# A change to a kernel

A Trainium2 kernel in raw Bass. Each change is traced through the code before it is run; then its result is given, and at the end why.

## The inputs

From the reference program:

~~~python
D_MODEL = 1024
BATCH = 1
SEQ = 256
DEPTH = 2
N_MIXERS = 4
HEAD_DIM = 64
N_HEADS = D_MODEL // HEAD_DIM
ROT_DIM = HEAD_DIM // 4
ROPE_THETA = 500000.0
Q_BLOCK = 128
DIL_CONFIGS = ((128, 1), (512, 4), (2048, 16))
N_HEADS_DIL = 8
DIL_GROUP_WIDTH = N_HEADS_DIL * HEAD_DIM
DIL_IN_WIDTH = len(DIL_CONFIGS) * 3 * DIL_GROUP_WIDTH
IDX_HEADS = 8
IDX_DIM = 64
TOPK_TOKENS = 256
DSA_IN_WIDTH = 3 * D_MODEL + IDX_HEADS * IDX_DIM + IDX_DIM + IDX_HEADS
MOBA_BLOCK = 256
MOBA_TOPK = 3
MOBA_Q_CHUNK = 32
D_FF = 4 * D_MODEL
PLE_DIM = 256
EPS = 1e-6
GRID_W = 64
CTX_LEN = 256
ROPE_THETA_2 = 10000.0
N_MOD = 6
MLA_HEADS = 8
MLA_NOPE = 64
MLA_ROPE = 32
MLA_V = 64
MLA_Q_RANK = 384
MLA_KV_RANK = 256
POOL_WINDOWS = (2, 4, 8, 16)
POOL_WIDTH = 512
POOL_GROUP = POOL_WIDTH // len(POOL_WINDOWS)
MIX0_IN = MLA_Q_RANK + MLA_KV_RANK + MLA_ROPE + POOL_WIDTH
MIX0_OUT = MLA_HEADS * MLA_V + POOL_WIDTH
GQA_HEADS = 8
GQA_KV_HEADS = 2
GQA_HEAD_DIM = 128
D_FF_2 = 2816
CONV_W = 3
def setup_inputs(seed=0):
    out = dict(first_inputs(seed))
    for name, value in second_inputs(seed + 1).items():
        if name != "x":
            out[name + "_2"] = value
    return out
def setup_inputs(seed=0):
    import zlib
    import numpy as np
    out = dict(_drawn_inputs(seed))
    spreads = {}
    factors = {'g_ple': 7.303,
     'ctx_2': 2.94,
     'b_mod_2': 2.848,
     'mla_g_q_2': 8.0,
     'mla_g_kv_2': 8.0,
     'pool_scale_2': 6.97,
     'gqa_g_q_2': 8.0,
     'gqa_g_k_2': 8.0,
     'ffn_conv_b_2': 8.0}
    for name, (base, spread) in spreads.items():
        noise = np.random.default_rng([zlib.crc32(name.encode()), seed]).standard_normal(out[name].shape)
        drawn = base * np.exp(spread * noise) if base else spread * noise
        out[name] = __import__('jax').numpy.asarray(drawn.astype(out[name].dtype))
    for name, factor in factors.items():
        out[name] = (out[name] * factor).astype(out[name].dtype)
    return out
~~~

## The kernel

This version passes the check below. Parts that the changes do not touch are left out, as marked.

~~~python
from contextlib import ExitStack
import concourse.bass as bass
import numpy as np
from concourse import mybir
F32 = mybir.dt.float32
F32R = mybir.dt.float32r
I32 = mybir.dt.int32
ALU = mybir.AluOpType
ACT = mybir.ActivationFunctionType
AX = mybir.AxisListType
P = 128
D = 1024
S = 256
T2 = 2 * S
KD = D // P
# ... lines 16 to 29 left out
SPLIT = 3
# ... lines 31 to 86 left out
    def after(self, family, key=None):
# ... lines 88 to 95 left out
def build(nc, A, out, noted, dry_stop=None):
    C = Counting(noted)
    with ExitStack() as ctx:
        for f in FAMILIES:
            C.sems[f] = ctx.enter_context(nc.semaphore(f))
# ... lines 101 to 104 left out
        def sb(name, shape, dt=F32):
            return ctx.enter_context(nc.sbuf_tensor(name, shape, dt))
# ... lines 107 to 123 left out
        cos1, sin1 = cossin[:, 0, :], cossin[:, 1, :]
# ... lines 125 to 130 left out
        cc = sb("cc", [P, KD, 2])
# ... lines 132 to 135 left out
        ps = ctx.enter_context(nc.psum_tensor("ps", [P, 8, 512], F32))
        def arena(name, shape, off, dt=F32):
            n = int(np.prod(shape[1:])) * 4
            assert off + n <= 65536, (name, off + n)
            return nc.alloc_sbuf_tensor_at(name, shape, dt, offset=HH0 + off)
        K = 1024
        rows = arena("rows", [P, 4, P], 62 * K)
# ... lines 143 to 149 stand in the diff
        sbt = arena("sbt", [P, 2, 384], 24 * K)
        sbe = arena("sbe", [P, 2, 384], 27 * K)
        sbl = arena("sbl", [P, 3, 384], 30 * K)
        sbf = arena("sbf", [P, 3, 384], 35 * K)
        sba = arena("sba", [P, 4, 384], 40 * K)
        o2 = arena("o2", [P, 2, 8, S], 46 * K, F32R)
        qk2 = arena("qk2", [P, 24, S], 0)
# ... lines 157 to 188 left out
        def mod_weights(m):
            n = m["slot"]
            return idle_half[:, 2 + 4 * n:6 + 4 * n, S:T2] if n < 3 else modw[:, n - 3, :, :]
        def mod_sum(st, a):
            if st["i"] < 5:
                return y[:, 4 * a:4 * a + 4, S:T2]
            if st["i"] == 9:
                return last_sums[a][:, :, :]
            return work[:, :, :, :].rearrange("p a b c -> p (a b) c") if a else sq[:, :, :].rearrange("p a (b c) -> p (a b) c", b=2)
# ... lines 198 to 200 left out
        phases = []
        def linear(name, W, nk, cols, T, kind, mode="T", m=P, xin=("u", 0), kmax=8, tok0=0, k0=0, split=True, last=None):
            job = dict(kind="linear", name=name, evac=kind, T=T, mode=mode, m=m, x=xin, tok0=tok0, groups=[])
            for g, (c0, nc_) in enumerate(cols):
# ... lines 205 to 208 left out
                for kn in sizes:
                    ck = dict(job=job, g=g, k=a, kn=kn, C=nc_, src=W[(k0 + a) * P:(k0 + a + kn) * P, c0:c0 + nc_],
# ... lines 211 to 220 left out
        def pairs(c0, n, w=256):
# ... lines 222 to 306 left out
        def jobs_at(name):
            return min((c["r"] for c in chunks if c["job"]["name"] == name), default=len(chunks))
        def unbroken(p, q):
# ... lines 310 to 312 left out
            if "stick_qk" in (p["name"], q["name"]):
                return False
            return all(o["kind"] == "linear" and "stat" not in o and o["evac"] != "gate" for o in between)
# ... lines 316 to 325 stand in the diff
            room = share.get(job["name"], 0)
            if (job.get("stat") or job["name"] == "stick_qk") and ck["g"] + 1 == len(job["groups"]):
# ... lines 328 to 353 stand in the diff
                        place += 1
                    mod_place[place] = st
                    free_at = place
        assert not todo or dry_stop is not None
# ... lines 358 to 404 left out
        gi = 0
# ... lines 406 to 418 left out
        def tail(p, g):
            return bool(p.get("stat")) and g + 1 == len(p["groups"])
        def tail_square(p, j):
            return sq[:, 1, j * S:(j + 1) * S] if p["T"] == S else sq[:, j, :]
        VREADS = {"qk1", "gate", "relu2", "y", "gated", "gated2", "conv", "poolw"}
        group_sem = {}
        for p in phases:
            if p["kind"] == "linear":
                for g in p["groups"]:
# ... lines 428 to 436 stand in the diff
            return [], [s + 2, s + SPLIT] if p["name"] in ("dil_out", "pool_w") else [s + SPLIT]
# ... lines 438 to 466 left out
        latent_bank = next((p["groups"][0][0]["gi"] % 2 * 2 for p in phases if p.get("name") == "uv"), 0)
        entry_i = next((p["i"] for p in phases if p["kind"] == "entry"), None)
# ... lines 469 to 513 left out
        def acc(g, T, cols=None):
            if g["job"]["evac"] == "qk1":
                return ps[:, g["gi"] % 2, :].rearrange("p (j c) -> p j c", j=2)
            b = (g["gi"] % 2) * 2
# ... lines 518 to 525 stand in the diff
                for pair in range(4):
                    for q in range(2):
# ... lines 528 to 585 left out
        def at(family, key=None):
            return C.sems[family], C.after(family, key)
# ... lines 588 to 592 left out
        def _(sp):
            with nc.allow_non_contiguous_dma(reason="small"):
                sp.dma_start(squares[:, 0:2, :], A["const_squares"][:, 0:2 * P].rearrange("p (j c) -> p j c", j=2)).then_inc(loaded["ident"], 16)
                for c in chunks:
                    r = c["r"]
                    for m in mod_dma.get(r, ()):
# ... lines 599 to 602 left out
                        for unit in range(2):
                            c0 = (m["c"] + unit) * 512
# ... lines 605 to 639 left out
        def _(pe):
            def up(family, key=None):
                return C.sems[family], C.raised("tensor", family, key)
# ... lines 643 to 673 left out
                    pe.wait_ge(*at(group_sem[c["gi"] - 2], ("group", c["gi"] - 2)))
# ... lines 675 to 688 left out
            pending = []
# ... lines 690 to 731 left out
                    pe.wait_ge(*at(group_sem[c["gi"] - 2 + t], ("group", c["gi"] - 2 + t)))
# ... lines 733 to 793 left out
            def linear_pe(p):
                T = p["T"]
                idle(p.get("idle", 0))
                for g, grp in enumerate(p["groups"]):
                    for c in grp:
# ... lines 799 to 801 left out
                            pe.wait_ge(*at(group_sem[c["gi"] - 2], ("group", c["gi"] - 2)))
# ... lines 803 to 805 left out
                        if p["mode"] == "T":
# ... lines 807 to 816 left out
                            for n, ((j, c0, m), k) in enumerate(steps):
# ... lines 818 to 821 left out
                                st, en = c["first"] and k == ks[0], c["last"] and k == ks[-1]
# ... lines 823 to 861 left out
                        step = context_step(p, g, grp.index(c))
# ... lines 863 to 880 left out
                        if p["name"] == "stick_v" and g == 1:
# ... lines 882 to 888 left out
                            for q in () if c["first"] else (2, 3, 0, 1):
                                if q == 0:
                                    pe.wait_ge(*at("rstd_ready", 1))
# ... lines 892 to 894 left out
                    if p["name"] == "stick_qk" and g == 0:
                        pe.wait_ge(loaded["more_rows"], 16 * 5)
                        pe.wait_ge(*at("turned_copied", ("ctx", 1)))
# ... lines 898 to 909 left out
                    if p["name"] == "dil_qk0" and g == 2:
                        pe.wait_ge(*at("turned_copied", (p["sums"], "root")))
                    swap_pending()
                    if rotation(p, g):
                        pending.append((p, g))
                if p["i"] + 1 == final_i:
# ... lines 916 to 921 stand in the diff
                        last = mm(ps[:, 4, 0:T], ones, tail_square(p, j), False, j == 1)
# ... lines 923 to 942 left out
            def ple_pe(p, half):
# ... lines 944 to 948 left out
                pe.wait_ge(*at(group_sem[c["gi"] - before], ("group", c["gi"] - before)))
                s = c["s"] % SPLIT
                for g in embedding_banks(p)[2 * half:2 * half + 2]:
                    for j in range(2):
                        o = ps[:, g, j * S:(j + 1) * S]
                        for k in range(2):
                            c0 = k * D + (2 * g + j) * P
# ... lines 956 to 975 left out
            def mod_products(r):
                st = mod_place.get(r)
                if st is None:
                    return
                pe.wait_ge(*at("mod_taken", ("set", st["i"])))
# ... lines 981 to 983 left out
                last.then_inc(*up("mod_added", st["i"]))
            def mod_turn(r):
                st = mod_place.get(r)
                if st is None:
                    return
                pe.wait_ge(*at("mod_rows", st["i"]))
                for j in range(4):
                    last = pe.transpose(ps[:, 6, j * P:(j + 1) * P], modrow[:, j * P:(j + 1) * P], ident)
                last.then_inc(*up("mod_turned", st["i"]))
            def context_turned(q):
                if q == 2:
                    pe.wait_ge(loaded["ctx"], 16)
                for k in (2 * q, 2 * q + 1):
# ... lines 997 to 1015 stand in the diff
                    for sem, value in ended(i):
# ... lines 1017 to 1041 left out
                elif kind == "stick":
# ... lines 1043 to 1055 left out
                    pe.wait_ge(*at("group_read_s", ("group", phases[i - 1]["groups"][0][0]["gi"])))
# ... lines 1057 to 1062 left out
                elif kind == "softmax":
                    units = softmax_units(p["what"])
                    wide = p["what"] == "dil"
                    bank_w = 384 if wide else 512
# ... lines 1067 to 1072 stand in the diff
                                pe.wait_ge(*at("max_ready", (i, n - 2)))
                            if not wide and n >= 4:
                                pe.wait_ge(*at("weights_exp", (i, n - 4)))
                        for j, (_, rhs, col) in enumerate(us[0]["prod"]):
                            width = rhs.shape[-1]
                            c0 = 0
                            while c0 < width:
# ... lines 1080 to 1145 left out
                    ahead = dict(mla=2, dil=1, gqa=4)[p["what"]]
                    for m in range(ahead):
                        if p["what"] == "mla" and m == 1:
                            pool_pe(phases[i - 1])
                            second = phases[i - 2]["groups"][1][0]["gi"]
                            pe.wait_ge(*at(group_sem[second], ("group", second)))
                        scores(m)
                    if wide:
                        pe.wait_ge(*at("mod_kept", 3))
                        last_values(0, 3)
                    q = phases[i + 1]
                    before_turn = dict(dil={7: (0,)}, mla={15: (5,)}, gqa={})[p["what"]]
                    behind_turn = dict(dil={7: (1,)}, mla={15: (6,)}, gqa={14: (0,), 15: (2,)})[p["what"]]
                    behind_attend = dict(dil={}, mla={13: (4,), 14: (7,)}, gqa={13: (1,), 14: (3, 4)})[p["what"]]
                    def banks_left():
                        for n in range(N - 4, N):
                            if wide and n % 2 * 2 == q["groups"][0][0]["gi"] % 2 * 2 and n >= N - 2:
                                pe.wait_ge(*at("max_ready", (i, n)))
                            if not wide and score_bank(p["what"], n) // 2 == q["groups"][0][0]["gi"] % 2:
# ... lines 1165 to 1186 left out
        def _(act):
            def up(family, key=None):
                return C.sems[family], C.raised("scalar", family, key)
            def own():
                return C.sems[C.last["scalar"][0]], C.last["scalar"][1]
            def split_high(s):
                if s >= len(splits):
                    return
                c = splits[s]
                n = c["kn"] * c["C"]
                act.wait_ge(landed[c["r"] % RAW], 16 * (c["r"] // RAW + 1))
                if s >= SPLIT:
                    act.wait_ge(*at("weights_used", s - SPLIT))
                act.wait_ge(*own())
                nc.scalar.activation(whi[:, s % SPLIT, 0:n], raw[:, c["r"] % RAW, 0:n], ACT.Copy).then_inc(
                    *up("weights_high", s))
# ... lines 1203 to 1218 left out
                nc.scalar.activation(small[:, 48:50], ps[:, 5, 0:2 * P].rearrange("p (t c) -> p t c", t=2)[:, :, 0], ACT.Copy).then_inc(
                    *up("turned_copied", (i, "root")))
# ... lines 1221 to 1229 stand in the diff
                nc.scalar.activation(silu[:, 0, :], vec[:, ROW["c_2"]:ROW["c_2"] + 8], ACT.Exp, scale=-1.0).then_inc(
                    *up("scalar_step"))
# ... lines 1232 to 1234 left out
            pending = []
            heads = [0]
            def head_rstd_pending():
                while pending:
# ... lines 1239 to 1245 left out
                    nc.scalar.activation(dst, dst, ACT.Exp, scale=-0.5).then_inc(*up("rstd_ready", ("head", n)))
# ... lines 1247 to 1394 left out
            def evac(p, grp):
# ... lines 1396 to 1415 left out
                elif kind == "v":
                    nt = T // P
                    C_ = c["C"]
# ... lines 1419 to 1424 left out
                    if name in ("stick_v", "stick_w") or name.startswith("dil_v"):
                        c0 = dict(stick_v=g * 512, stick_w=768)[name] if name.startswith("stick") else int(name[-1]) * 512 + g * C_
# ... lines 1427 to 1509 left out
            def mod_rows(r):
                st = mod_place.get(r)
# ... lines 1512 to 1554 left out
            for p in phases:
                kind, i = p["kind"], p["i"]
                early, late = late_splits(p)
# ... lines 1558 to 1565 left out
                if kind == "init":
# ... lines 1567 to 1576 left out
                    act.dma_start(xin[:, 2:4, :], A["ctx_2"][0].rearrange("(t p) d -> p t d", p=P)).then_inc(loaded["ctx"], 16)
# ... lines 1578 to 1586 left out
                    split_high(1)
                    for g in range(4):
                        if g >= 2:
                            act.wait_ge(*at("stat_summed", (1, g - 2)))
                        act.wait_ge(*own())
                        act.wait_ge(*at("normed", ("x", g)))
# ... lines 1593 to 1602 stand in the diff
                    act.wait_ge(*own())
                    nc.scalar.activation(rstd[:, 0:S], lnv[:, 0:S], ACT.Exp, scale=-0.5).then_inc(*up("rstd_ready", 1))
# ... lines 1605 to 1639 left out
                elif kind == "linear":
                    if "sums" in p:
                        rstd_of(p["sums"], S)
# ... lines 1643 to 1649 stand in the diff
                            root_columns(p["sums"])
                        if p.get("stat") and grp[0]["g"] >= 1:
# ... lines 1652 to 1659 left out
                        for c in grp[:-1]:
                            if c["s"]:
                                split_high(c["s"] + SPLIT)
# ... lines 1663 to 1684 stand in the diff
                        latent_behind(p, grp[0]["g"])
                        if p["name"].startswith("ff_out") and grp[0]["g"] == 2:
# ... lines 1687 to 1716 left out
                elif kind == "scale":
                    gate = phases[i - 1]
# ... lines 1719 to 1733 left out
                elif kind == "stick":
                    values = phases[i - 1]["groups"][0]
# ... lines 1736 to 1749 left out
                elif kind == "softmax":
                    units = softmax_units(p["what"])
                    N = len(units)
                    def exp_(u):
# ... lines 1754 to 1756 left out
                        W = u["W"]
# ... lines 1758 to 1766 left out
                    def copy_(u):
                        n = u["n"]
                        W = u["W"]
# ... lines 1770 to 1796 left out
                    step, lag = (2, 1) if p["what"] == "mla" else (1, 3)
                    for u in units[0:step]:
                        exp_(u)
                        if p["what"] == "mla":
                            pool_high(i, u["n"])
                    for n in range(0, N, step):
                        for u in units[n + step:n + 2 * step]:
                            exp_(u)
                        if p["what"] == "mla" and n < 4:
# ... lines 1806 to 1813 stand in the diff
                            high_(units[n - lag])
                    for u in units[N - lag:]:
# ... lines 1816 to 1828 left out
        def _(dve):
            def up(family, key=None):
                return C.sems[family], C.raised("vector", family, key)
            def own():
                return C.sems[C.last["vector"][0]], C.last["vector"][1]
            def split_low(s):
                if s >= len(splits):
                    return
                c = splits[s]
                n = c["kn"] * c["C"]
                dve.wait_ge(*at("weights_high", s))
                dve.wait_ge(*own())
                nc.vector.tensor_tensor(wlo[:, s % SPLIT, 0:n], raw[:, c["r"] % RAW, 0:n], whi[:, s % SPLIT, 0:n].bitcast(F32), ALU.subtract).then_inc(
                    *up("weights_low", s))
# ... lines 1843 to 1958 left out
            def pool_low(t):
# ... lines 1960 to 1962 left out
                nc.vector.scalar_tensor_tensor(ul[:, 4 + t, :], ps[:, 4 + t, :], sc, uh[:, 4 + t, :].bitcast(F32), ALU.mult, ALU.subtract).then_inc(
                    *up("group_read_v", ("pool", t)))
                C.note("group_read_v", ("group", pool_group))
            def first_half_added(p, g):
                l, which = p["mod"]
                for k in (2 * g, 2 * g + 1):
                    for s_, sl in segs(p["T"]):
                        dve.wait_ge(*own())
                        nc.vector.scalar_tensor_tensor(h[:, k, sl], y[:, k, sl], mod_at(l, which, k, s_), h[:, k, sl], ALU.mult, ALU.add).then_inc(
                            *up("vector_step"))
            def angles():
                dve.wait_ge(loaded["pos"], 16)
                dve.wait_ge(loaded["freq"], 16)
                dve.wait_ge(*own())
                nc.vector.tensor_copy(ang[:, :], posi[:, :]).then_inc(*up("vector_step"))
                dve.wait_ge(*own())
                nc.vector.tensor_scalar(ang[:, :], ang[:, :], freq[:, 0:1], None, ALU.mult).then_inc(*up("vector_step"))
                magic = 12582912.0
                c1 = 6.28125
# ... lines 1982 to 1988 stand in the diff
                    dve.wait_ge(*own())
                    nc.vector.tensor_scalar(y[:, 0, 0:S], y[:, 0, 0:S], magic, magic, ALU.add, ALU.subtract).then_inc(
                        *up("vector_step"))
                    dve.wait_ge(*own())
                    nc.vector.scalar_tensor_tensor(t, y[:, 0, 0:S], -c1, ang[:, :], ALU.mult, ALU.add).then_inc(
                        *up("vector_step"))
                    dve.wait_ge(*own())
                    nc.vector.scalar_tensor_tensor(t, y[:, 0, 0:S], -c2, t, ALU.mult, ALU.add).then_inc(
                        *up("vector_step"))
                    dve.wait_ge(*own())
                    nc.vector.scalar_tensor_tensor(t, y[:, 0, 0:S], -c3, t, ALU.mult, ALU.add).then_inc(
                        *up("vector_step"))
                    dve.wait_ge(*own())
                    nc.vector.tensor_scalar(t, t, off * 2 * np.pi, 3.1415925, ALU.add, ALU.min).then_inc(
                        *up("vector_step"))
                    dve.wait_ge(*own())
                    nc.vector.tensor_scalar(t, t, -3.1415925, None, ALU.max).then_inc(*up("normed", "angles"))
            def conditioning():
                dve.wait_ge(*at("weights_exp", "cond"))
                dve.wait_ge(*own())
                nc.vector.tensor_scalar(silu[:, :, :], silu[:, :, :], 1.0, None, ALU.add).then_inc(*up("vector_step"))
                dve.wait_ge(*own())
                nc.vector.reciprocal(silu[:, :, :], silu[:, :, :]).then_inc(*up("vector_step"))
                gain_q = vec[:, ROW["gqa_g_q"]:ROW["gqa_g_q"] + 1]
                dve.wait_ge(*own())
                nc.vector.tensor_scalar(gain_q, gain_q, P ** -0.5, None, ALU.mult).then_inc(*up("vector_step"))
                for n, name in enumerate(("c_2", "c_ctx_2")):
                    dve.wait_ge(*own())
                    nc.vector.tensor_tensor(cc[:, :, n], vec[:, ROW[name]:ROW[name] + 8], silu[:, n, :], ALU.mult).then_inc(
                        *up("vector_step"))
            pending = []
# ... lines 2020 to 2040 left out
            def rotate_pending():
                while pending:
                    q, g = pending.pop()
                    tile = rotation(q, g)[0]
                    if turned_ahead:
                        turned_ahead.pop()
                    else:
                        turn_pairs(q, g)
                    if q["evac"] in ("qg", "kg"):
                        t, rs = ((tile, y[:, swaps[0] % 2, :].rearrange("p (t c) -> p t c", t=2)) if q["evac"] == "qg"
                                 else (kg[:, :, :], y[:, 2:4, :]))
                        dve.wait_ge(*at("rstd_ready", ("head", swaps[0])))
                        dve.wait_ge(*own())
                        nc.vector.tensor_tensor(t, t, rs, ALU.mult).then_inc(*up("rotated", swaps[0]))
                    swaps[0] += 1
# ... lines 2056 to 2079 left out
            def fold_squares(p, g):
                T = p["T"]
                pair = [sq[:, g % 2, j * S:(j + 1) * S] if T == S else sq[:, j, :] for j in range(2)]
                total = rstd[:, 0:T]
                dve.wait_ge(*at("stat_squares", (p["i"], g)))
                if g >= 1:
                    dve.wait_ge(*own())
                    nc.vector.tensor_tensor(total, total, pair[0], ALU.add).then_inc(*up("vector_step"))
                dve.wait_ge(*own())
                nc.vector.tensor_tensor(total, pair[0] if g == 0 else total, pair[1], ALU.add).then_inc(
                    *up("squares_folded", (p["i"], g)))
# ... lines 2091 to 2143 left out
            def mod_keep(r):
                st = mod_place.get(r)
                if st is None:
                    return
                l, c0, c1, nv = st["l"], st["c0"], st["c1"], len(st["vecs"])
# ... lines 2149 to 2151 left out
                dve.wait_ge(*at("mod_turned", st["i"]))
                for s_ in range(nv):
                    dve.wait_ge(*own())
                    nc.vector.tensor_tensor(dst[:, :, :, s_], sums[:, :, :, s_, 0], base, ALU.add).then_inc(*up("mod_kept", st["i"]))
                for which in (1, 4):
                    if c0 <= 2 * which < c1:
                        scales = modc[:, l, 8 * which:8 * which + 8, 0:nv]
# ... lines 2159 to 2177 stand in the diff
                b = hd % 3
                dve.wait_ge(*at("weights_exp", (stick_i, hd)))
# ... lines 2180 to 2182 left out
                nc.vector.scalar_tensor_tensor(sbf[:, b, :], ps[:, 2 + hd % 4, 0:384], 0.0, sbl[:, b, :], ALU.max, ALU.add).then_inc(
# ... lines 2184 to 2186 left out
                nc.vector.tensor_tensor(f, f, past2, ALU.mult).then_inc(*up("fail_ready", (stick_i, hd)))
            def stick_mask(hd):
# ... lines 2189 to 2191 left out
                nc.vector.scalar_tensor_tensor(a, a, 1.0, past2, ALU.min, ALU.mult).then_inc(*up("masked", (stick_i, hd)))
# ... lines 2193 to 2197 left out
            def stick_scaled(p, g):
# ... lines 2199 to 2201 left out
                nc.vector.scalar_tensor_tensor(
                    (k1 if g % 2 else q1)[:, g // 2 * 2:g // 2 * 2 + 2, :], acc(c, S), 1.0 if g % 2 else HD ** -0.5, root_wide(2), ALU.mult, ALU.mult).then_inc(
# ... lines 2204 to 2222 left out
            for p in phases:
                kind, i = p["kind"], p["i"]
                early, late = late_splits(p)
# ... lines 2226 to 2290 left out
                elif kind in ("join", "scale"):
# ... lines 2292 to 2303 left out
                    def residual_low(k):
                        dve.wait_ge(*at("operand_high", (i, k)))
                        dve.wait_ge(*own())
                        nc.vector.scalar_tensor_tensor(ul[:, k, 0:S], h[:, k, 0:S], gain(p, k, "pre"), uh[:, k, 0:S].bitcast(F32), ALU.mult, ALU.subtract).then_inc(
                            *up("operand_low", (i, k)))
                    if kind == "join":
                        dve.wait_ge(*at("rstd_ready", i - 1))
# ... lines 2311 to 2325 left out
                elif kind == "linear":
                    if p["name"] == "stick_qk":
                        stick_projections(p)
                    for grp in p["groups"] if p["name"] not in ("stick_qk", "stick_w", "dil_w") else ():
                        if p["mode"] == "V":
# ... lines 2331 to 2354 stand in the diff
                        if p["name"] == "dil_qk0" and g == 1:
                            dve.wait_ge(*at("rstd_ready", p["sums"]))
                            for turn in (cos1, sin1):
                                dve.wait_ge(*own())
                                nc.vector.tensor_tensor(turn, turn, rstd[:, 0:S], ALU.mult).then_inc(*up("vector_step"))
                        if p["evac"] == "gate":
# ... lines 2361 to 2403 left out
                elif kind == "softmax":
                    units = softmax_units(p["what"])
                    N = len(units)
                    def max_(u):
# ... lines 2408 to 2411 left out
                        if u["mask"] is not None:
# ... lines 2413 to 2418 left out
                            nc.vector.tensor_tensor_reduce(
                                thirds(pr[:, n % 4, 0:W]), ps[:, bank:bank + 2, 0:384] if t > 1 else ps[:, bank, 0:384],
                                thirds(masks[:, u["mask"]:u["mask"] + W]),
                                -u["scale"], -NEG, ALU.add, ALU.min, accum_out=small[:, b:b + 1]).then_inc(*up("max_ready", (i, n)))
                        else:
                            dve.wait_ge(*own())
                            nc.vector.tensor_reduce(small[:, b:b + 1], ps[:, score_bank(p["what"], n), 0:W], AX.X, ALU.max, negate=True).then_inc(*up("max_ready", (i, n)))
                    def norm_(u):
# ... lines 2427 to 2431 left out
                        nc.vector.tensor_scalar(pr[:, n % 4, 0:W], pr[:, n % 4, 0:W], small[:, 12 + b:13 + b], None, ALU.mult).then_inc(
                            *up("weights_normed", (i, n)))
                    def low_(u):
                        t0 = u["col"] - u["q"] * P
                        dve.wait_ge(*at("operand_high", (i, u["pair"])))
                        dve.wait_ge(*own())
                        nc.vector.tensor_tensor(ul[:, u["opair"], t0:t0 + S], ps[:, 6 + u["pair"] % 2, 0:S], uh[:, u["opair"], t0:t0 + S].bitcast(F32), ALU.subtract).then_inc(
# ... lines 2439 to 2445 stand in the diff
                        for u in units[0:step]:
                            norm_(u)
                            pool_low(u["n"])
                    turned_first = lambda n: p["what"] == "dil" and n % 4 == 1
                    for n in range(0, N, step):
                        for u in units[n + step:n + 2 * step] if not turned_first(n) else ():
# ... lines 2452 to 2459 stand in the diff
                            pool_low(2 + n // 2)
                        if turned_first(n):
                            max_(units[n + 1])
                        if step == 1 and n >= lag and units[n - lag]["ends"]:
                            low_(units[n - lag])
                    for u in units[N - lag:]:
                        if u["ends"]:
                            low_(u)
                elif kind == "final":
                    dve.wait_ge(*at("rstd_ready", i - 1))
                    dve.wait_ge(*at("turned", (i, 7)))
                    for t in range(2):
                        dve.wait_ge(*own())
                        nc.vector.tensor_scalar(xin[:, t, 512:1024], ps[:, output_bank(t, 1), :], small[:, 50 + t:51 + t], None, ALU.mult).then_inc(
# ... lines 2474 to 2494 left out
~~~

## The check

Each version is built for the chip and then run in the instruction-level simulator with its race detector on. The run must end, and the outputs must be finite and agree with the reference within bounds. A version can fail by a data race, a semaphore race, a deadlock, NaN or inf, wrong values, a read of memory that it has not written, or a refusal by the build. The simulator fills memory that was never written with NaN and refuses most reads of bytes that still belong to an earlier tile.

## Change 1, to the kernel above

~~~diff
--- before.py
+++ after.py
@@ -143,7 +143,6 @@
         xin = arena("xin", [P, 4, D], 46 * K)
         posi = arena("posi", [P, S], 40 * K, I32)
         ang = arena("ang", [P, S], 41 * K)
-        turns = arena("turns", [P, 2, S], 42 * K)
         q1 = arena("q1", [P, 8, S], 0)
         k1 = arena("k1", [P, 8, S], 8 * K)
         v1 = arena("v1", [P, 2, D], 16 * K)
@@ -316,10 +315,9 @@
         sets = []
         for a, b in [(n, n + 2) for n in range(0, 16, 2)] + [(16, 20), (20, 24)]:
             sets.append(dict(i=len(sets), l=a // 12, c0=a % 12, c1=a % 12 + b - a, vecs=(0, 1) if b - a == 2 else (0,)))
-        share = dict(stick_v=2, stick_out=1, ff_in0=2, ff_out0=2, dil_qk0=1, dil_v0=1, dil_qk1=1, dil_v1=1,
-                     ff_out1=2, up00=4, down00=4, up01=4, down01=4)
+        share = dict(stick_v=2, stick_qk=2, stick_out=1, ff_in0=1, ff_out0=2, dil_v0=1, dil_v1=1, ff_in1=1, ff_out1=2, up00=4, down00=4, up01=4, down01=4)
         mod_steps, mod_place, mod_dma, mod_tiles = {}, {}, {}, []
-        todo = [(st, c, k) for st in sets for c in range(st["c0"], st["c1"], 2) for k in range(KD)]
+        todo = [(st, c, k, v) for st in sets for c in range(st["c0"], st["c1"], 2) for k in range(KD) for v in st["vecs"]]
         free_at, early = 1, 0
         for ck in chunks:
             r, job = ck["r"], ck["job"]
@@ -328,26 +326,25 @@
                 room = 0
             if r + 1 < len(chunks) and phases[chunks[r + 1]["job"]["i"] - 1]["kind"] in ("stick", "softmax") and chunks[r + 1]["job"] is not job:
                 room = 0
-            if job["name"] == "ff_in0" and ck["g"] not in (1, 4, 7, 9, 12, 14):
-                room = 0
-            if job["name"] == "stick_v" and r > 2:
-                room = 0
-            if job["name"] == "stick_out" and ck["g"] == 2:
+            if job["name"] == "ff_in0" and ck["g"] == 0 or job["name"] == "stick_v" and r > 2 or job["name"] == "stick_qk" and ck["g"] > 1:
                 room = 0
             while room > 0 and todo and r >= free_at and (todo[0][0]["i"] < 5) == (r < jobs_at("mix_p")):
-                st, c, k = todo[0]
-                n = len(mod_tiles)
-                early += st["i"] < 5
-                slot = n % 3 if st["i"] < 5 else 3 + (n - early) % 2
-                earlier = [m for m in mod_tiles if m["slot"] == slot]
-                if earlier and earlier[-1]["r"] == r:
-                    break
+                st, c, k, v = todo[0]
+                if v == 0:
+                    n = len(mod_tiles)
+                    early += st["i"] < 5
+                    slot = n % 3 if st["i"] < 5 else 3 + (n - early) % 2
+                    earlier = [m for m in mod_tiles if m["slot"] == slot]
+                    if earlier and earlier[-1]["r"] == r:
+                        early -= st["i"] < 5
+                        break
+                    m = dict(n=n, set=st, c=c, k=k, slot=slot, nth=len(earlier), earlier=earlier[-1] if earlier else None)
+                    mod_tiles.append(m)
+                    mod_dma.setdefault((earlier[-1]["r"] if earlier else r - 3) + 7, []).append(m)
                 todo.pop(0)
-                m = dict(n=n, set=st, c=c, k=k, slot=slot, nth=len(earlier), earlier=earlier[-1] if earlier else None, r=r)
-                mod_tiles.append(m)
-                mod_steps.setdefault(r, []).append(m)
-                mod_dma.setdefault((earlier[-1]["r"] if earlier else r - 3) + 7, []).append(m)
-                room -= len(st["vecs"])
+                mod_tiles[-1]["r"] = r
+                mod_steps.setdefault(r, []).append((mod_tiles[-1], v))
+                room -= 1
                 if not todo or todo[0][0] is not st:
                     place = r + 2
                     while place + 3 < len(chunks) and not unbroken(chunks[place]["job"], chunks[place + 3]["job"]):
@@ -428,9 +425,13 @@
                     group_sem[g[0]["gi"]] = "group_read_v" if p["evac"] in VREADS else "group_read_s"
                 if p.get("stat") == "y":
                     group_sem[p["groups"][-1][0]["gi"]] = "group_read_s"
+        def behind_tail(p):
+            if p["kind"] != "linear" or not p.get("stat") or len(p["groups"][-1]) > 1:
+                return []
+            return [g[-1]["s"] + SPLIT for g in p["groups"][1 if p["name"] == "dil_out" else 2:3]]
         def late_splits(p):
             if p["kind"] == "linear" and p["name"] == "uv":
-                return [], [g[-1]["s"] + SPLIT for g in p["groups"]]
+                return [], [p["groups"][-1][-1]["s"] + SPLIT]
             if p["kind"] != "linear" or phases[p["i"] + 1]["kind"] in ("linear", "final", "dump", "cnorm"):
                 return [], []
             s = p["groups"][-1][-1]["s"]
@@ -518,8 +519,9 @@
             return ps[:, b:b + 2, 0:T]
         def segs(T):
             return [(s, slice(s * S, (s + 1) * S)) for s in range(T // S)]
+        grouped_bank = max([2 - p["groups"][0][0]["gi"] % 2 * 2 for p in phases if p.get("name") == "gqa_v"], default=0)
         def score_bank(what, n):
-            return (n + (latent_bank if what == "mla" else 0)) % 4
+            return (n + (latent_bank if what == "mla" else grouped_bank)) % 4
         def softmax_units(what):
             units = []
             if what == "dil":
@@ -916,6 +918,8 @@
                     output_sums(p)
                 elif p.get("stat"):
                     pe.wait_ge(*at("squares_folded", (p["i"], 2)))
+                    if entry_i is not None and p["i"] == entry_i - 4:
+                        pe.wait_ge(*at("rstd_ready", "ctx"))
                     mm(ps[:, 4, 0:T], ones, rstd[:, 0:T], True, False)
                     for j in range(2):
                         pe.wait_ge(*at("stat_squares", (p["i"], "tile", j)))
@@ -997,19 +1001,19 @@
                     for t in range(2):
                         last = pe.transpose(ps[:, 4 + q, (k % 2) * S + t * P:(k % 2) * S + (t + 1) * P], xin[:, 2 + t, k * P:(k + 1) * P], ident)
                 last.then_inc(*up("turned", ("ctx", q)))
-            def last_linear(i):
+            def last_linear(i, what):
                 if swaps[0]:
                     pe.wait_ge(*at("rotated", swaps[0] - 1))
                 latent = phases[i - 1]["evac"] == "poolw"
                 p = phases[i - 2] if latent or phases[i - 1]["name"] == "dil_w" else phases[i - 1]
-                for grp in p["groups"][0:1] if latent else p["groups"][-2:]:
+                for grp in p["groups"][0:1] if latent else p["groups"][-2:] if what != "gqa" else ():
                         pe.wait_ge(*at(group_sem[grp[0]["gi"]], ("group", grp[0]["gi"])))
             for p in phases:
                 kind, i = p["kind"], p["i"]
                 if kind not in ("linear", "cnorm"):
                     swap_pending()
                 if kind == "softmax":
-                    last_linear(i)
+                    last_linear(i, p["what"])
                 elif kind == "stick":
                     pass
                 elif kind not in ("apply", "join", "scale", "entry", "cnorm"):
@@ -1067,6 +1071,9 @@
                     heads_of = 2 if p["what"] != "gqa" else 1
                     def scores(m):
                         us = units[m * heads_of:(m + 1) * heads_of]
+                        if p["what"] == "gqa" and m == 2:
+                            values = phases[i - 1]["groups"][0][0]["gi"]
+                            pe.wait_ge(*at(group_sem[values], ("group", values)))
                         for u in us:
                             n = u["n"]
                             if wide and n >= 2:
@@ -1221,9 +1228,9 @@
             def angles():
                 act.wait_ge(*at("normed", "angles"))
                 act.wait_ge(*own())
-                nc.scalar.activation(sin1, turns[:, 0, :], ACT.Sin).then_inc(*up("scalar_step"))
-                act.wait_ge(*own())
-                nc.scalar.activation(cos1, turns[:, 1, :], ACT.Sin).then_inc(*up("scalar_step"))
+                nc.scalar.activation(sin1, sin1, ACT.Sin).then_inc(*up("scalar_step"))
+                act.wait_ge(*own())
+                nc.scalar.activation(cos1, cos1, ACT.Sin).then_inc(*up("scalar_step"))
                 nc.scalar.preload_act_table_set("natural_log_exp_and_others")
             def conditioning_exp():
                 act.wait_ge(*own())
@@ -1593,10 +1600,11 @@
                         nc.scalar.activation(sq[:, g % 2, :].rearrange("p (t c) -> p t c", t=2), h[:, 2 * g:2 * g + 2, 0:S], ACT.Square).then_inc(*up("stat_squares", (1, g)))
                         if g == 1:
                             split_high(2)
+                            split_high(3)
+                            split_high(4)
                     act.wait_ge(*at("turned", "rows"))
                     act.wait_ge(*own())
                     nc.scalar.activation(vec[:, 16:at_row], ps[:, 5, S + 16:S + at_row], ACT.Copy).then_inc(*up("moved", "rows"))
-                    split_high(3)
                     act.wait_ge(*at("stat_summed", (1, 3)))
                     act.wait_ge(*own())
                     nc.scalar.activation(lnv[:, 0:S], ps[:, 4, 0:S], ACT.Ln, scale=1.0 / D, bias=small[:, 40:41]).then_inc(*up("scalar_step"))
@@ -1643,7 +1651,6 @@
                     if p["name"] == "stick_v":
                         conditioning_exp()
                     if p["name"] == "stick_qk":
-                        angles()
                         stick_projections(p)
                     for grp in p["groups"] if p["name"] not in ("stick_qk", "stick_w", "dil_w") else ():
                         if p["name"] == "dil_qk0" and grp[0]["g"] == 2:
@@ -1663,22 +1670,25 @@
                             mod_rows(c["r"] - 1)
                             context_part(context_step(p, c["g"], grp.index(c)))
                         latent_ahead(p, grp[0]["g"])
-                        already = bool(pending) or (p["evac"] == "gate" and grp[-1]["s"] + SPLIT not in early + late)
-                        if p["evac"] == "gate" and already:
+                        already = bool(pending) or (
+                            (p["evac"] == "gate" or p["name"] == "uv" and grp[0]["g"] == 0) and grp[-1]["s"] + SPLIT not in early + late)
+                        if (p["evac"] == "gate" or p["name"] == "uv") and already:
                             split_high(grp[-1]["s"] + SPLIT)
                         evac(p, grp)
-                        if already and p["evac"] != "gate":
+                        if already and p["evac"] != "gate" and p["name"] != "uv":
                             split_high(grp[-1]["s"] + SPLIT)
                         head_rstd_pending()
                         if p["evac"] in ("qg", "kg"):
                             pending.append((p, grp[0]["g"]))
                         elif rotation(p, grp[0]["g"]):
                             heads[0] += 1
+                        if p["name"] == "ff_out0" and grp[0]["g"] == 1:
+                            angles()
                         mod_rows(grp[-1]["r"] - 1)
                         if p["name"] == "stick_v" and grp[0]["g"] == 1:
                             for q in (2, 3, 0, 1):
                                 context_copied(q)
-                        if not already and grp[-1]["s"] + SPLIT not in early + late:
+                        if not already and grp[-1]["s"] + SPLIT not in early + late and grp[-1]["s"] > 1:
                             split_high(grp[-1]["s"] + SPLIT)
                         if p["evac"] == "gate":
                             context_part(context_step(p, grp[0]["g"], 0))
@@ -1806,8 +1816,6 @@
                             pool_high(i, 2 + n // 2)
                         for u in units[n:n + step]:
                             copy_(u)
-                        if p["what"] == "mla" and n == 4:
-                            split_high(phases[i + 1]["groups"][0][0]["s"])
                         if p["what"] == "dil" and n == 2:
                             last_values_copied()
                         if n >= lag and units[n - lag]["ends"]:
@@ -1982,7 +1990,7 @@
                 c2 = float(np.float32(2 * np.pi - c1))
                 c3 = 2 * np.pi - c1 - c2
                 for n, off in enumerate((0.0, 0.25)):
-                    t = turns[:, n, :]
+                    t = (sin1, cos1)[n]
                     dve.wait_ge(*own())
                     nc.vector.tensor_scalar(y[:, 0, 0:S], ang[:, :], 1 / (2 * np.pi), off, ALU.mult, ALU.add).then_inc(
                         *up("vector_step"))
@@ -2159,19 +2167,18 @@
                         dve.wait_ge(*own())
                         nc.vector.tensor_scalar(scales, scales, 1.0, None, ALU.add).then_inc(*up("mod_kept", st["i"]))
             def mod_scaled(r):
-                for m in mod_steps.get(r, ()):
+                for m, v in mod_steps.get(r, ()):
                     k, st = m["k"], m["set"]
                     if k == 0 and m["c"] == st["c0"] and st["i"] > 0:
                         dve.wait_ge(*at("mod_added", st["i"] - 1))
                     dve.wait_ge(mod_landed[m["slot"]], 32 * (m["nth"] + 1))
-                    for v in st["vecs"]:
-                        total = mod_sum(st, v if len(st["vecs"]) == 2 else (m["c"] - st["c0"]) // 2)
-                        dve.wait_ge(*own())
-                        if k == 0:
-                            nc.vector.tensor_scalar(total, mod_weights(m), cc[:, k, v:v + 1], None, ALU.mult).then_inc(*up("mod_taken", m["n"]))
-                        else:
-                            nc.vector.scalar_tensor_tensor(total, mod_weights(m), cc[:, k, v:v + 1], total, ALU.mult, ALU.add).then_inc(
-                                *up("mod_taken", m["n"]))
+                    total = mod_sum(st, v if len(st["vecs"]) == 2 else (m["c"] - st["c0"]) // 2)
+                    dve.wait_ge(*own())
+                    if k == 0:
+                        nc.vector.tensor_scalar(total, mod_weights(m), cc[:, k, v:v + 1], None, ALU.mult).then_inc(*up("mod_taken", m["n"]))
+                    else:
+                        nc.vector.scalar_tensor_tensor(total, mod_weights(m), cc[:, k, v:v + 1], total, ALU.mult, ALU.add).then_inc(
+                            *up("mod_taken", m["n"]))
                     C.note("mod_taken", ("set", st["i"]))
             past2 = squares[:, 7:8, :].to_broadcast([P, 2, P])
             def stick_fail(hd):
@@ -2331,24 +2338,31 @@
                             rotate_pending()
                         if p["evac"] == "gated2" and tail(p, grp[0]["g"]):
                             first_half_added(p, grp[0]["g"])
+                        if tail(p, grp[0]["g"]) and len(grp) > 1:
+                            fold_squares(p, grp[0]["g"] - 1)
                         for c in grp[:-1]:
                             split_low(c["s"] + SPLIT)
-                            if c["r"] == 0:
-                                angles()
-                                conditioning()
                             mod_keep(c["r"] - 3)
                             mod_scaled(c["r"])
                             context_part(context_step(p, c["g"], grp.index(c)))
                         g = grp[0]["g"]
-                        if tail(p, g):
+                        if tail(p, g) and len(grp) == 1:
                             fold_squares(p, g - 1)
                         evac(p, grp)
+                        for s in behind_tail(p) if tail(p, g) else ():
+                            if s not in early + late:
+                                split_low(s)
                         if p["evac"] == "qg":
                             turn_ahead()
                         if p.get("stat") and 1 <= g and not tail(p, g):
                             fold_squares(p, g - 1)
-                        if grp[-1]["s"] + SPLIT not in early + late:
+                        if p["evac"] == "qk2" and (p["name"] != "dil_qk0" or g > 1):
+                            rotate_pending()
+                        if grp[-1]["s"] + SPLIT not in early + late + behind_tail(p):
                             split_low(grp[-1]["s"] + SPLIT)
+                        if grp[-1]["r"] == 1:
+                            angles()
+                            conditioning()
                         mod_keep(grp[-1]["r"] - 3)
                         if p["evac"] != "qk2":
                             mod_scaled(grp[-1]["r"])
@@ -2439,7 +2453,7 @@
                             *up("operand_low", (i, u["pair"])))
                     if units[0]["mask"] is not None:
                         dve.wait_ge(loaded["arena"], p["arena_value"])
-                    step, lag = (2, 3) if p["what"] == "mla" else (1, 4)
+                    step, lag = (2, 3) if p["what"] == "mla" else (1, 5)
                     for u in units[0:step]:
                         max_(u)
                     if p["what"] == "mla":
@@ -2452,8 +2466,6 @@
                             max_(u)
                         for u in units[n:n + step] if p["what"] != "mla" or n else ():
                             norm_(u)
-                        if p["what"] == "mla" and n == 4:
-                            split_low(phases[i + 1]["groups"][0][0]["s"])
                         if step == 2 and n >= lag and units[n - lag]["ends"]:
                             low_(units[n - lag])
                         if p["what"] == "mla" and n < 4:
~~~

### Trace

1. The hunks in order.
- `turns` leaves the arena (42K to 44K).
- `share`, `todo` and the mod placement loop go from one entry per tile to one per `(tile, v)`.
- `behind_tail` is new, and `late_splits` for `uv` shrinks to one entry.
- `grouped_bank` rotates the gqa score banks.
- PE gains a wait on `("rstd_ready","ctx")`. `last_linear` waits on no group for gqa, and `scores(2)` gains a group wait.
- ACT `angles` works in place on `sin1`/`cos1` and moves to `ff_out0` group 1.
- ACT issues `split_high(3)` and `split_high(4)` inside the square loop at `g == 1`.
- `uv` group 0 splits before its evacuation, and the mla `n == 4` split goes from both engines.
- DVE `angles`/`conditioning` move behind chunk 1. `fold_squares`, `rotate_pending` and some `split_low` calls move.
- `mod_scaled` unpacks `(m, v)`, and the lag for dil/gqa becomes 5.

2. `turns`. DVE now writes `t = (sin1, cos1)[n]`, ending with `up("normed","angles")`. ACT waits `at("normed","angles")`, then applies Sin in place, with `own()` before each. The shape [P,S] is the same. The first visible later use is `tensor_tensor(turn, turn, rstd...)` at `dil_qk0` g 1. It waits `rstd_ready` of `p["sums"]`, which ACT raises after `ff_out0`, so the Sin results precede it. No old name is left in the printed lines.

3. Does the lost early ACT wait expose `ang` (41K)? `sba` covers 40K to 46K and is used in the stick phase. ACT no longer waits on the angles before that phase. DVE runs `angles` after chunk 1 and only later serves `stick_qk` through `stick_projections` with `own()` chains. ACT's stick work follows products of those projections, so a DVE value later than the angles stands in between. The exact sba wait is omitted; the visible dependency points the safe way.

4. Is chunk 1 really the end of a group? `if grp[-1]["r"] == 1` must fire once. The ple products read `k * D + c0` for two k, so a chunk holds 2048 columns. `stick_v` group 0, 8 x 512, is then two chunks, r 0,1; group 1 is r 2,3. Group 0 ends at r = 1 and the calls fire. The first mod work has `free_at = 1`, so r = 1, and `conditioning()` precedes `mod_scaled(1)`. `cc` is written before it is read.

5. ACT splits of `stick_v`. Splits 3 and 4 come from the entry loop. Group 0 skips c.s = 0, and the end of s = 1 is skipped by `grp[-1]["s"] > 1`. Group 1 gives 5 and 6. Each split happens once.

6. Can split 3 or 4 block inside the square loop? `split_high(3)` waits `weights_used(0)` and split 4 waits `weights_used(1)`. ACT has raised `stat_squares(1,0)` and `(1,1)` only. If PE summed squares 2 and 3 before chunk 0, this would be a cycle. The PE entry lines are omitted. The loop body itself produces only squares, so the operands of chunks 0 and 1 do not come from iterations 2 and 3. PE's visible wait on `rstd_ready` 1 sits at the second chunk of group 1, ahead of reusing bank 4, which suits sums taken alongside or after group 0. The old split 2 at `g == 1` also suits PE streaming chunks meanwhile. This stays an open risk that no printed line turns into a cycle.

7. Mod placement. At v = 0 a tile is created; every v pops one entry and sets `mod_tiles[-1]["r"] = r`. For share 2 at r = 1, (k0,v0) and (k0,v1) use slot 0. At r = 2 it is slot 1. With share 1 a tile spans two chunks and keeps the later r, which is what the next owner of the slot reads. `early` is restored on the break. `mod_taken` for n is raised twice, as in the old inner loop, so the last value is the one to wait for. At k == 0 both v initialise their own total after the `mod_added` wait. Capacity for the five early sets is 80 steps. About 4 in stick_v, 4 in stick_qk, 3 in stick_out, 15 in ff_in0 and 24 in ff_out0 give 50, and the dil values, ff_in1 and ff_out1 bring more than 40 further. The assertion on `todo` should hold.

8. Does `stick_qk` run its mod steps? Its DVE work is in `stick_projections`, whose group loop is partly omitted. The old placement code already zeroed room for the last `stick_qk` group, which suggests support but proves nothing.

9. `behind_tail`. Take `dil_out` chunks b..b+3. Groups 1 and 2 defer b+4 and b+5; the tail uses b+3, split low at group 0. Behind the tail b+4 is split, while b+5 and b+6 are in `late`. Nothing PE needs for the tail is deferred. For a multi-chunk tail the list is empty and the fold moves earlier. It still waits `stat_squares (i,2)`, so the order holds.

10. `uv`. With chunks a, a+1 and pool_w at a+2, the old late list held a+3 and a+4, and mla n == 4 did a+3. Now a+3 is split at `uv` group 0: ACT waits `weights_used(a)`, already issued by PE, and DVE follows through the generic line. a+4 is still in both late lists. No split is lost or doubled.

11. gqa banks. If `gqa_v` uses pair 0, `grouped_bank` is 2, so scores 0 and 1 use banks 2,3 and scores 2 and 3 use 0,1. Scores 2 waits the values' group read, and PE order covers 3. Banks 2,3 held the preceding group, expected to be qg; `last_linear` waits `rotated` of the last swap, which follows that evacuation. With `ahead` = 4 the value evacuation is also waited for before any attend reads it. A bank conflict between engines, which the Trainium skill's "PSUM — Partial Sum Buffer" says is an error per bank and quadrant, is excluded. At the end, units 12 and 13 share the next projection's pair, and `banks_left` uses the same function.

12. Lag 5. For gqa, taking two units per pair, pair k ends at 2k+1 and low comes at iteration 2k+6, behind `max_(2k+7)` and `norm_(2k+6)`. PE's attend of 2k+4 may wait for that low. Scores 2k+7 are issued at 2k+3. Exp 2k+6 comes behind copy 2k+4, whose turn precedes the attend. No cycle. For dil the low is at 4k+8, and scores for 4k+9 are issued a pair step earlier; it also runs. The last loop takes `units[N - 5:]`, matching `n >= lag`.

13. Rotation. For dil_qk0 the early call starts at g = 2, after cos and sin are scaled at g = 1. At g = 2 PE has issued the swap of g 1 behind its matmuls, needing no later `split_low`. The added PE wait on `"ctx"` protects bank 4; the ACT line raising it is omitted, so its position cannot be checked.

14. Weighing. No printed line fails. The riskiest new access is the gqa score write into the rotated pair, closed by `pe.wait_ge(*at(group_sem[values], ("group", values)))` and the `rotated` wait. The remaining doubt is a deadlock from the early `split_high(3)`/`split_high(4)` or the `ctx` wait, both depending on omitted PE and ACT order. The forecast is a pass.

Verdict before the run: it passes the check (chance of passing: 70 in 100).

### Result

The version deadlocked.

~~~text
DeadlockException: Deadlock detected!
simulate(): machine quiescent with 5 timeline(s) still parked — deadlock:
  Core 0: PE waits for DVE, DVE waits for PE.
  Core 0: PE is stuck at I-4126 (EventSemaphore, just before kernel.py:646): mod_kept (Sem132) is 7 and must be >= 9. DVE I-16450 (TensorTensor, kernel.py:2163) would add 1, but comes 312 instructions after I-15977, where DVE is stuck; 14 more instructions would add to it.
  Core 0: DVE is stuck at I-15977 (EventSemaphore, just before kernel.py:2433): scores (Sem116) is 18 and must be >= 19. PE I-4153 (Matmult, kernel.py:646) would add 1, but comes 26 instructions after I-4126, where PE is stuck; 61 more instructions would add to it.
  Core 0: PL is stuck at I-18845 (EventSemaphore): barrier_Pool_Activation_PE_DVE_SP_gather (Sem96) is 0 and must be >= 4. ACT I-18836 (Drain, just after kernel.py:1830) would add 1, but comes 1408 instructions after I-12407, where ACT is stuck; 3 more instructions would add to it.
  Core 0: ACT is stuck at I-12407 (EventSemaphore, just before kernel.py:1786): turned (Sem119) is 14 and must be >= 15. PE I-4170 (Matmult, kernel.py:1104) would add 1, but comes 42 instructions after I-4126, where PE is stuck; 80 more instructions would add to it.
  Core 0: SP is stuck at I-336 (DMACopy, kernel.py:612): weights_low (Sem101) is 74 and must be >= 75. DVE I-16126 (TensorTensor, kernel.py:1849) would add 1, but comes 105 instructions after I-15977, where DVE is stuck; 138 more instructions would add to it.
~~~

## Trying a fix

PE waits for `mod_kept` to be 9 and sees 7; DVE waits for `scores` 19, which PE raises later. Sets 0, 1 and 2 raise 2, 3 and 2, hence 7; set 3 makes 9. The only printed wait for 9 is `pe.wait_ge(*at("mod_kept", 3))` in the dil softmax. Sets 0 to 3 need 64 steps. The new `share` gives step 7's 50, and likely 4 in `dil_v0` and `dil_v1`: set 2 ends at 48, set 3 only in `ff_in1`, behind the softmax. The old shares, with `dil_qk0` and `dil_qk1`, likely finished set 3. The wait likely keeps `last_values` off bank 6 until DVE has read the newest turned set. It must name set 2 now. Restoring shares would undo the new placement. No other printed wait names a fixed set.

~~~diff
--- before.py
+++ after.py
@@ -1159,5 +1159,5 @@
                         scores(m)
                     if wide:
-                        pe.wait_ge(*at("mod_kept", 3))
+                        pe.wait_ge(*at("mod_kept", 2))
                         last_values(0, 3)
                     q = phases[i + 1]
~~~

Set 2 brings `mod_kept` to 7, the value already reached in the message, so PE goes on to `last_values(0, 3)` and the later scores. Set 3 is turned only after this softmax, so no newer read of bank 6 is left unguarded. The risk is in what the deadlock hid: the lag of 5, the rotated gqa banks, and later waits in left-out lines. Those traced cleanly, which makes a pass likely but not certain. Chance of passing: 82 in 100.

The patched version passed the check.

The run confirms that the wait for set 3 was the fault; the patched version was not run on a chip. The patch cures it: set 2 is kept before the phase, and the change stays whole. "Those traced cleanly" is false: left-out lines could not be traced, and steps 6 and 13 left doubts open. The bank 6 reading and the `dil_v0`/`dil_v1` count are guesses. The 50 is a ceiling, since `free_at` passes over chunks after each finished set, and that `ff_in1` is where set 3 finishes is also a guess: the message shows only that DVE keeps it 312 instructions behind its own stop. The literal 2 must follow any later change of `share`.

## Why change 1 failed

Two in-order streams cannot each wait for a later instruction of the other. Here PE waits for set 3 to be kept, and DVE can keep it only after a score that PE issues behind that wait. Before the change, whole tiles and the shares of `dil_qk0` and `dil_qk1` likely finished set 3 ahead of this phase. A chip would hang too: the Trainium skill's "Debugging Trainium Hangs" lists unsatisfiable semaphore waits as a cause. That is not run.

The trace in hindsight. No step visited `pe.wait_ge(*at("mod_kept", 3))`. Beside slot reuse and semaphore counts, step 7 asked of the schedule only whether all 80 early steps fit before `mix_p`, closing with "The assertion on `todo` should hold". Its own count of 50 through `ff_out0`, set against 4 x 16 = 64, showed set 3 unfinished there. It did not ask which phase each set now lands in, or who waits for a fixed set number.

Under the same widths the old rule placed a whole tile wherever room was above 0: at most 44 steps through `ff_out0`, and up to 24 more in the dilated projections, less what `free_at` passes over.

Step 12's "it also runs" for dil traced the scores without this wait, and the phase stopped near its start in the failing version. The lag of 5 is not the fault: it stands in the patched version, and so does the gqa order that the step called free of a cycle. Step 14's "No printed line fails" is false: the `mod_kept` wait is printed and is where PE stuck. The step placed the deadlock doubt on `split_high(3)`/`split_high(4)` and the `ctx` wait. Those lines stand unchanged in the patched version, which passed, so neither deadlocks there.

To carry over. When a change moves work to later slots of a schedule, find every wait on an item of that work, above all one that names it by a fixed number. Check that the engine that raises the item can still reach it without anything that the waiting engine does behind the wait.
